# A change to a kernel

A Trainium2 kernel in raw Bass. Each change is traced through the code before it is run; then its result is given, and at the end why.

## The inputs

From the reference program:

~~~python
D_MODEL = 2048
BATCH = 1
SEQ = 256
DEPTH = 1
MEM_LEN = 256
MEM_HEADS = 4
MEM_HEAD_DIM = D_MODEL // MEM_HEADS
BLOCK_Q = 128
SB_HEADS = 8
SB_HEAD_DIM = D_MODEL // 16
SB_WIDTH = SB_HEADS * SB_HEAD_DIM
DIFF_HEADS = 8
DIFF_V_DIM = D_MODEL // 16
DIFF_QK_DIM = DIFF_V_DIM // 2
DIFF_Q_WIDTH = DIFF_HEADS * 2 * DIFF_QK_DIM
DIFF_WIDTH = DIFF_HEADS * DIFF_V_DIM
MIX_WIDTH = SB_WIDTH + DIFF_WIDTH
IN_SPLITS = (SB_WIDTH, SB_WIDTH, SB_WIDTH, DIFF_Q_WIDTH, DIFF_Q_WIDTH, DIFF_WIDTH)
IN_WIDTH = sum(IN_SPLITS)
ROPE_DIM = DIFF_QK_DIM // 4
ROPE_THETA = 500000.0
PEER_HEADS = 8
N_KEYS = 128
N_EXPERTS = N_KEYS * N_KEYS
PEER_TOPK = 16
PEER_QUERY_DIM = 256
PEER_HALF = PEER_QUERY_DIM // 2
PEER_TOKEN_BLOCK = 128
LN_EPS = 1e-5
RMS_EPS = 1e-6
DEEPNORM_ALPHA = (2 * DEPTH) ** 0.25
DEEPNORM_BETA = (8 * DEPTH) ** -0.25
kernel_name = "hybrid_stickbreak_diffattn_peer_deepnorm"
_drawn_inputs = setup_inputs
def setup_inputs(seed: int = 0) -> dict:
    key = jax.random.key(seed)
    ks = jax.random.split(key, 24)
    f32 = jnp.float32
    beta = DEEPNORM_BETA
    nrm = lambda k, shape: jax.random.normal(k, shape, dtype=f32)
    col_scale = jnp.concatenate([jnp.ones((2 * SB_WIDTH,), f32), beta * jnp.ones((SB_WIDTH,), f32),
                                 jnp.ones((2 * DIFF_Q_WIDTH,), f32), beta * jnp.ones((DIFF_WIDTH,), f32)])
    mkv_scale = jnp.concatenate([jnp.ones((D_MODEL,), f32), beta * jnp.ones((D_MODEL,), f32)])
    return {
        "x": nrm(ks[0], (BATCH, SEQ, D_MODEL)),
        "mem": nrm(ks[1], (BATCH, MEM_LEN, D_MODEL)),
        "w_in": nrm(ks[2], (DEPTH, D_MODEL, IN_WIDTH)) * (D_MODEL ** -0.5) * col_scale,
        "sb_norm_gain": 1.0 + 0.02 * nrm(ks[3], (DEPTH, SB_HEADS, SB_HEAD_DIM)),
        "df_lambda": 0.1 * nrm(ks[4], (DEPTH, 4, DIFF_QK_DIM)),
        "df_subln_gain": 1.0 + 0.02 * nrm(ks[5], (DEPTH, DIFF_V_DIM)),
        "w_o": nrm(ks[6], (DEPTH, MIX_WIDTH, D_MODEL)) * (MIX_WIDTH ** -0.5) * beta,
        "ln1_gain": 1.0 + 0.02 * nrm(ks[7], (DEPTH, D_MODEL)),
        "ln1_bias": 0.02 * nrm(ks[8], (DEPTH, D_MODEL)),
        "w_mq": nrm(ks[9], (DEPTH, D_MODEL, D_MODEL)) * (D_MODEL ** -0.5),
        "w_mkv": nrm(ks[10], (DEPTH, D_MODEL, 2 * D_MODEL)) * (D_MODEL ** -0.5) * mkv_scale,
        "w_mo": nrm(ks[11], (DEPTH, D_MODEL, D_MODEL)) * (D_MODEL ** -0.5) * beta,
        "ln2_gain": 1.0 + 0.02 * nrm(ks[12], (DEPTH, D_MODEL)),
        "ln2_bias": 0.02 * nrm(ks[13], (DEPTH, D_MODEL)),
        "w_pq": nrm(ks[14], (DEPTH, D_MODEL, PEER_HEADS * PEER_QUERY_DIM)) * (D_MODEL ** -0.5),
        "peer_sub_keys": nrm(ks[15], (DEPTH, 2, N_KEYS, PEER_HALF)) * (PEER_HALF ** -0.5),
        "peer_u": nrm(ks[16], (DEPTH, N_EXPERTS, D_MODEL)) * (D_MODEL ** -0.5),
        "peer_v": nrm(ks[17], (DEPTH, N_EXPERTS, D_MODEL)) * beta,
        "ln3_gain": 1.0 + 0.02 * nrm(ks[18], (DEPTH, D_MODEL)),
        "ln3_bias": 0.02 * nrm(ks[19], (DEPTH, D_MODEL)),
    }
def setup_inputs(seed=0):
    import zlib
    import numpy as np
    out = dict(_drawn_inputs(seed))
    spreads = {}
    factors = {'df_lambda': 3.234,
     'ln3_gain': 23.036,
     'ln3_bias': 23.541,
     'df_subln_gain': 2.676,
     'sb_norm_gain': 2.927}
    for name, (base, spread) in spreads.items():
        noise = np.random.default_rng([zlib.crc32(name.encode()), seed]).standard_normal(out[name].shape)
        drawn = base * np.exp(spread * noise) if base else spread * noise
        out[name] = __import__('jax').numpy.asarray(drawn.astype(out[name].dtype))
    for name, factor in factors.items():
        out[name] = (out[name] * factor).astype(out[name].dtype)
    return out
~~~

## The kernel

This version passes the check below. Parts that the changes do not touch are left out, as marked.

~~~python
import math
from collections import namedtuple
from contextlib import ExitStack
import concourse.bass as bass
from concourse import mybir
F32 = mybir.dt.float32
F32R = mybir.dt.float32r
U32 = mybir.dt.uint32
ALU = mybir.AluOpType
ACT = mybir.ActivationFunctionType
AX_X = mybir.AxisListType.X
P = 128
# ... lines 13 to 21 left out
        self.eng, self.sem, self.base, self.n = eng, sem, 0, 0
# ... lines 23 to 25 left out
    def wait(self, but=0):
# ... lines 27 to 33 left out
def layer_program(nc, x, mem, w_in, sb_gain, df_lambda, df_gain, w_o, ln1_g, ln1_b, w_mq, w_mkv,
                  w_mo, ln2_g, ln2_b, w_pq, sub_keys, peer_u, peer_v, ln3_g, ln3_b, rope, out):
    D = x.shape[2]
    NT = x.shape[1] // P
    T = NT * P
    KB = D // P
    SK = 2
    NS = KB // SK
# ... lines 42 to 47 left out
    NKEY = sub_keys.shape[2]
    TOPK = 16
    MH = 4
    MB = KB // MH
    SB_SCALE, DF_SCALE, M_SCALE = DH ** -0.5, QD ** -0.5, (D // MH) ** -0.5
    assert (P, T, KB, NP) == (DH, 2 * P, 16, 4) and NKEY == P and PH == SBH == 8
    x_rows = x[0].rearrange("(t p) n -> p t n", p=P)
    mem_rows = mem[0].rearrange("(t p) n -> p t n", p=P)
    out_rows = out[0].rearrange("(t p) n -> p t n", p=P)
    gates_dram = nc.dram_tensor("gates_scratch", (P * P * T,), F32, kind="Internal").ap()
    x2_dram = nc.dram_tensor("x2_scratch", (P, NT * D), F32, kind="Internal").ap()
    picked_dram = nc.dram_tensor("x2_picked_scratch", (16, D), F32, kind="Internal").ap()
    gates_by_one = gates_dram.rearrange("(e one) -> e one", one=1)
    gates_by_expert = gates_dram.rearrange("(e t) -> e t", t=T)
    with ExitStack() as ctx:
        def sb(name, cols, dt=F32):
            return ctx.enter_context(nc.sbuf_tensor(name, [P, cols], dt))
        def sem(name):
            return ctx.enter_context(nc.semaphore(name))
        RC = NT * D
        RAW, SPLIT = 8, 4
        SC = SK * BANK
        base = -(-nc.sbuf_base // 32) * 32
        TEMPS = 5632
        MASKS = 3 * P + T
        arena = sb("arena", 7 * RC + (RAW + 2 * SPLIT) * SC + TEMPS + MASKS + SBW)
        def at(name, col, cols, dt=F32):
            return nc.alloc_sbuf_tensor_at(name, [P, cols], dt, offset=base + 4 * col)
        RING = (RAW + 2 * SPLIT) * SC
# ... lines 77 to 83 stand in the diff
        ta = at("temps", TA, TEMPS)
        ta_parts = at("temp_parts", TA, TEMPS, F32R)
        sbg = at("sb_gains", TA + TEMPS, SBW)
        masks = at("masks", TA + TEMPS + SBW, MASKS)
        before, neg_after, neg_ones = [masks[:, n * P:(n + 1) * P] for n in range(3)]
        causal = masks[:, 3 * P:3 * P + T]
        split_ring = at("split_ring", RAW * SC, 2 * SPLIT * SC, F32R)
        def blocks(r):
            return r[:, :].rearrange("p (k t) -> p k t", k=KB)
        def rows(r):
            return r[:, :].rearrange("p (t n) -> p t n", t=NT)
        def parts(hi, lo):
            return [[r[:, k * T:(k + 1) * T] for k in range(KB)] for r in (hi, lo)]
        def mixed_rest(k):
            kind, b, hh = k // SBH, k % SBH // 2, k % 2
            c = kind * D + hh * SBW + b * T
            return p3[:, c:c + T]
        xT = memT = parts(p0, p4)
# ... lines 102 to 107 stand in the diff
            return r1[:, n * 4 * T:(n + 1) * 4 * T].rearrange("p (b t) -> p b t", b=4)
        sb_v, df_v = rows(r2)[:, :, 0:SBW], rows(r2)[:, :, SBW:D]
        z1 = rows(r0)
        x1 = rows(r2)
        df_qk = rows(r3)
        gain_b, bias_b = r4[:, 0:D], r4[:, D:2 * D]
        x_in, mkT, x2 = rows(r5), blocks(r5), rows(r5)
        mem_in, mv, key_scores = rows(r6), rows(r6), rows(r6)
        def slots(r, n, first=0):
            return [r[:, (first + s) * SC:(first + s + 1) * SC] for s in range(n)]
        raw, w_hi, w_lo = slots(ring, RAW), slots(split_ring, SPLIT), slots(split_ring, SPLIT, SPLIT)
        UW = KB // 2 * P
        US = 3
        UNITS = 2 * NKEY
        SEARCHES = NT * PH
        EARLY = 3
        SPREAD = SEARCHES - EARLY
        PER = 18
        PICKED = 16
        GROUPED = P // PICKED
        ET = T - PICKED
        LINES = 2 * P * PICKED // P
        LINE_FROM, SUM_FROM, LINE_STEP = 20, 132, 3
        DOTS_AT, GELU_QUAD, WEIGH_AT = 116, 30, 126
        TURN_AT, RESIDUAL_AT = 174, 245
        u_raw = [at(f"u_raw{s}", HOME[5] + s * UW, UW) for s in range(US)]
        u_t = [at(f"u_turned{s}", HOME[5] + (US + s) * UW, UW) for s in range(US)]
# ... lines 135 to 140 stand in the diff
        PAIR, OUT_T = 2 * ET, T
        r0_end, r1_end, r5_end = HOME[0] + RC, HOME[1] + RC, HOME[5] + RC
        v_raw = [at("v_raw0", HOME[0] + 2 * HALF, HALF), at("v_raw1", HOME[5] + HALF, HALF),
                 at("v_raw2", HOME[5], HALF), at("v_raw3", HOME[1] + 2 * HALF, HALF)]
        v_hi = [at("v_hi0", HOME[5] + 2 * HALF, HALF, F32R), at("v_hi1", HOME[3] + 2 * HALF, HALF, F32R)]
        v_lo = [at("v_lo0", TA + TEMPS + SBW // 2, HALF, F32R), at("v_lo1", HOME[3] + 3 * HALF, HALF, F32R)]
        e_pair = [at("e_pair0", TA + 4096, 2 * PAIR, F32R), at("e_pair1", r5_end - HALF, 2 * PAIR, F32R)]
        g_pair = [at(f"g_pair{s}", r0_end - HALF + s * PAIR, PAIR) for s in range(2)]
        by_block = lambda a: a.rearrange("p (b t) -> p b t", b=2)
        e_hi = [by_block(e[:, :])[:, :, 0:ET] for e in e_pair]
        e_lo = [by_block(e[:, :])[:, :, ET:PAIR] for e in e_pair]
        out_t = [[at("first_out_t0", r0_end - HALF, HALF), at("first_out_t1", r1_end - HALF, HALF)],
                 [at(f"second_out_t{n}", 5 * RC + n * HALF, HALF) for n in range(2)]]
        out_turned = at("out_turned", 2 * RC, 2 * HALF)
        dumped = at("dumped", 5 * RC + 2 * HALF, HALF)
        x2_back, y_out = rows(at("x2_back", 0, RC)), rows(at("y_out", RC, RC))
        ends = at("last_gain_bias", 2 * RC, 2 * D)
        gain3_b, bias3_b = ends[:, 0:D], ends[:, D:2 * D]
        lines = [r3[:, 0:D], ta[:, 0:D], ta[:, D:2 * D]]
        x2_lines = line_sum = r1[:, 0:D]
        held_hi, held_lo = [[at(f"held_{n}{j}", 3 * RC + (2 * j + m) * HALF, HALF, F32R) for j in range(HELD_V)]
# ... lines 162 to 168 left out
        ident = sb("ident", P)
        rope_cs = sb("rope_cs", NT * 2 * ROT)
        dfg = sb("dfg", DH)
        keysT = sb("keysT", 2 * NKEY)
# ... lines 173 to 198 left out
        keys_in = ta[:, 0:2 * NKEY]
# ... lines 200 to 222 left out
        ps = ctx.enter_context(nc.psum_tensor("ps", [P, 8, BANK], F32))
        def bank(b, n=1):
# ... lines 225 to 234 left out
        qk_copied = sem("qk_copied")
        roped = sem("roped")
        k_staged, df_staged = sem("k_staged"), sem("df_staged")
        z_ready, dfT_ready, dfT_copied = sem("z_ready"), sem("dfT_ready"), sem("dfT_copied")
        e_ready, sp_ready = sem("e_ready"), sem("sp_ready")
        s_ready, stick_ready = sem("s_ready"), sem("stick_ready")
        smax_ready, p_ready, wexp_in, wexp_out = sem("smax_ready"), sem("p_ready"), sem("wexp_in"), sem("wexp_out")
        w_ready, pw_ready = sem("w_ready"), sem("pw_ready")
        o_ready, pT_ready, pT_copied = sem("o_ready"), sem("pT_ready"), sem("pT_copied")
        ss_ready, ms_ready, rms_ready, o_normed = sem("ss_ready"), sem("ms_ready"), sem("rms_ready"), sem("o_normed")
        do_ready, oT_ready, oT_hi, oT_copied = sem("do_ready"), sem("oT_ready"), sem("oT_hi"), sem("oT_copied")
        z_landed, gb_landed = sem("z_landed"), sem("gb_landed")
        var_ready, rstd_ready, x_ready = sem("var_ready"), sem("rstd_ready"), sem("x_ready")
        cs_ready, cmax_ready, cp_ready, cn_ready = sem("cs_ready"), sem("cmax_ready"), sem("cp_ready"), sem("cn_ready")
        cT_ready, cT_copied = sem("cT_ready"), sem("cT_copied")
        co_ready, co_hi, co_copied = sem("co_ready"), sem("co_hi"), sem("co_copied")
        keys_landed, keysT_ready, keysT_copied = sem("keys_landed"), sem("keysT_ready"), sem("keysT_copied")
        ks_ready, ks_copied = sem("ks_ready"), sem("ks_copied")
        spilled, x2_spilled, x2_landed = sem("spilled"), sem("x2_spilled"), sem("x2_landed")
        zeros_set, zeroed, g_added = sem("zeros_set"), sem("zeroed"), sem("g_added")
        sc_ready, top_ready, ntop_ready, gexp_ready = sem("sc_ready"), sem("top_ready"), sem("ntop_ready"), sem("gexp_ready")
        gsum_ready, gate_ready, idx_ready = sem("gsum_ready"), sem("gate_ready"), sem("idx_ready")
# ... lines 257 to 262 stand in the diff
        v_used, row_done = sem("v_used"), sem("row_done")
        tile_done, tile_copied, tile_taken = sem("tile_done"), sem("tile_copied"), sem("tile_taken")
        out_turned_ready, first_out_landed, half_z_done = sem("out_turned_ready"), sem("first_out_landed"), sem("half_z_done")
        pick_ready, pick_landed, x2_lines_landed = sem("pick_ready"), sem("pick_landed"), sem("x2_lines_landed")
        line_folded, pad_set = sem("line_folded"), sem("pad_set")
        line_landed = [sem(f"line_landed{s}") for s in range(3)]
        line_used, line_acted, line_weighed = sem("line_used"), sem("line_acted"), sem("line_weighed")
        waited, waited_dve = sem("waited"), sem("waited_dve")
        z_done, sum_done, mean_done, square_done = sem("z_done"), sem("sum_done"), sem("mean_done"), sem("square_done")
        y_ready, y_stored = sem("y_ready"), sem("y_stored")
        idle_tile_set = sem("idle_tile_set")
        PS = 2 * NS
        IN_PAIRS = w_in.shape[2] // (2 * BANK)
        MKV0 = IN_PAIRS
        WO0 = MKV0 + w_mkv.shape[2] // (2 * BANK)
        MQ0 = WO0 + NP // 2
        MO0 = MQ0 + NP // 2
        PQ0 = MO0 + NP // 2
        BODIES = SBH // 2
        CREDIT = 2
        HELD = 3
        QUERY_LOADS = PQ0 * (PS // RAW)
        block = ctx.enter_context(nc.Block())
        @block.sync
        def _(sp):
# ... lines 288 to 309 left out
            def load_query_weights(pair, js):
                rows_of = w_pq[0].rearrange("(m q k s) n -> m q s k n", m=2, q=4, k=KB // 2)
# ... lines 312 to 325 left out
            def load_u(i, h, slot):
                src = peer_u[0][bass.ds(i * P, P), h * (D // 2):(h + 1) * (D // 2)]
                src = src.rearrange("(c r) (q x) -> q r c x", c=4, q=4)
                for q in range(4):
                    dst = u_raw[slot][32 * q:32 * q + 32, :].rearrange("p (c x) -> p c x", c=4)
                    sp.dma_start(dst, src[q]).then_inc(u_landed[slot], 16)
# ... lines 332 to 347 left out
            def load_gates(pair, b):
                src = gates_by_expert[bass.ds(pair * 2 * P, 2 * P), 0:ET].rearrange("(b p) t -> p b t", b=2)
                sp.dma_start(by_block(g_pair[b][:, :]), src).then_inc(g_landed[b], 16)
            def load_v(block, h, slot):
                sp.dma_start(v_raw[slot][:, :], peer_v[0][bass.ds(block * P, P), h * HALF:(h + 1) * HALF])\
                    .then_inc(v_landed[slot], 16)
# ... lines 354 to 363 left out
            sp.wait_ge(u_used, UNITS)
            load_v(3, 0, 3)
            def load_pair_of_blocks(pair, h, b, gates):
                n = pair * 2 + h * NKEY
# ... lines 368 to 389 left out
        def _(pe):
            def turn(src, group, nth):
                if nth >= 4:
                    pe.wait_ge(turned_taken, nth - 3)
                for k in (2 * group, 2 * group + 1):
                    for t in range(NT):
                        c = (k % 2) * T + t * P
                        m = nc.tensor.transpose(ps[:, 4 + nth % 4, c:c + P], src[:, t, k * P:(k + 1) * P], ident[:, :])
                m.then_inc(turned, 1)
            def part_products(kind, w, parts_of, nth, b0, opens=False, closes=False):
                for k in range(SK):
                    kk = nth * SK + k
                    first, last = kk == 0 and opens, kk == KB - 1 and closes
                    for nb in range(NT if kind == "rows" else 4):
                        for n, a in enumerate(parts_of):
                            if kind == "rows":
                                m = nc.tensor.matmul(ps[:, b0 + nb, :], a[kk][:, nb * P:(nb + 1) * P],
                                                     w[:, k * BANK:(k + 1) * BANK], start=first and n == 0, stop=last)
                            else:
                                m = nc.tensor.matmul(ps[:, b0 + nb // 2, (nb % 2) * T:(nb % 2 + 1) * T],
                                                     w[:, k * BANK + nb * P:k * BANK + (nb + 1) * P], a[kk],
                                                     start=first and nb % 2 == 0 and n == 0, stop=last and nb % 2 == 1,
                                                     skip_group_check=True)
# ... lines 413 to 423 left out
            def joined_slices(js, pair, b0):
                for j in js:
# ... lines 426 to 428 left out
                    for k in range(SK):
                        kk = j % NS * SK + k
                        for nb in range(4):
                            nc.tensor.matmul(ps[:, b0 + nb, :].rearrange("p (m t) -> p m t", m=2),
                                             w_hi[j % SPLIT][:, k * BANK + nb * P:k * BANK + (nb + 1) * P],
                                             x_lo_hi[:, :, kk * T:(kk + 1) * T], start=kk == 0, stop=False,
                                             skip_group_check=True)
                    pe.wait_ge(lo_ready, pair * PS + j + 1)
                    for k in range(SK):
                        kk = j % NS * SK + k
                        for nb in range(4):
                            m = nc.tensor.matmul(ps[:, b0 + nb, T:2 * T],
                                                 w_lo[j % SPLIT][:, k * BANK + nb * P:k * BANK + (nb + 1) * P],
                                                 xT[0][kk], start=False, stop=kk == KB - 1, skip_group_check=True)
                    m.then_inc(w_used, 1)
            def last_panel(pair, acts, flip):
# ... lines 445 to 449 left out
                for t in range(NT):
                    for j in ends:
                        hi, lo = w_hi[j % SPLIT], w_lo[j % SPLIT]
                        for k in range(SK):
                            kk = j % NS * SK + k
                            a_hi, a_lo = acts[0][kk], acts[1][kk]
                            for n, (a, w) in enumerate(((a_hi, hi), (a_hi, lo), (a_lo, hi))):
                                m = nc.tensor.matmul(ps[:, b0 + t, :], a[:, t * P:(t + 1) * P],
                                                     w[:, k * BANK:(k + 1) * BANK], start=False,
                                                     stop=kk == KB - 1 and n == 2)
# ... lines 460 to 500 left out
            def attention_body(b, kind):
# ... lines 502 to 514 left out
                for hh in range(2):
                    for q in range(2):
                        for t in range(NT):
                            m = nc.tensor.transpose(ps[:, 4 + hh, (q * NT + t) * P:(q * NT + t + 1) * P],
                                                    df_st[:, t, q, hh * P:(hh + 1) * P], ident[:, :])
# ... lines 520 to 536 left out
                for hh in range(2):
                    pe.wait_ge(sp_ready, b * 2 + hh + 1)
                    nc.tensor.matmul(ps[:, 2 + hh, 0:ZC], neg_after[:, :], sp_z[hh], start=True, stop=False,
                                     skip_group_check=True)
                    nc.tensor.matmul(ps[:, 2 + hh, P:T], neg_ones[:, :], sp_z[hh][:, T:ZC], start=False, stop=True,
                                     skip_group_check=True).then_inc(stick_ready, 1)
# ... lines 543 to 553 left out
                for hh in range(2):
                    pe.wait_ge(pw_ready, b * 2 + hh + 1)
                    for c, src in enumerate((s_t0[:, 2 * hh, :], s_t1[hh][:, 0, 0:P], s_t1[hh][:, 0, P:T])):
                        m = nc.tensor.transpose(ps[:, 4 + hh, c * P:(c + 1) * P], src, ident[:, :])
# ... lines 558 to 570 left out
                for c in range(4):
                    m = nc.tensor.transpose(ps[:, 2, c * P:(c + 1) * P], sb_n[:, c, :], ident[:, :])
# ... lines 573 to 575 left out
                for c in range(4):
                    m = nc.tensor.transpose(ps[:, 7, c * P:(c + 1) * P], df_n[:, c, :], ident[:, :])
# ... lines 578 to 587 left out
            keep_clock(7, p1, 14, BANK)
            def turn_norm(src, nth, done, pair, acts):
                def turn_group(g):
                    pe.wait_ge(x_ready, done + g + 1)
# ... lines 592 to 618 left out
            def turn_shares(h):
# ... lines 620 to 622 left out
                for m_t in range(NT):
                    for t in range(NT):
                        m = nc.tensor.transpose(ps[:, h, m_t * T + t * P:m_t * T + (t + 1) * P],
                                                c_p[:, h, t, m_t * P:(m_t + 1) * P], ident[:, :])
# ... lines 627 to 644 left out
            for g in range(KB // 2):
# ... lines 646 to 648 left out
            for pair in range(MO0, MO0 + NP // 2):
                for s in range(2):
# ... lines 651 to 654 left out
                    elif pair < MO0 + NP // 2 - 1 or s == 0:
                        panel("rows", s, pair, coT, flip=1)
                    else:
                        last_panel(pair, coT, 1)
            pe.wait_ge(keys_landed, 16)
            for n in range(2):
                m = nc.tensor.transpose(ps[:, 7, n * P:(n + 1) * P], keys_in[:, n * NKEY:(n + 1) * NKEY], ident[:, :])
            m.then_inc(keysT_ready, 1)
            keep_clock(6, p1, 13, BANK)
            pe.wait_ge(keysT_copied, 1)
            turn_norm(x2, 24, 8, PQ0, x2T)
            def key_products(pair, s):
                pe.wait_ge(proj_taken, pair * 2 + s + 1 + CREDIT)
                pe.wait_ge(ks_copied, pair * 2 + s - 2 * PQ0 + CREDIT - 1)
                for t in range(NT):
                    for n in range(4):
                        m = nc.tensor.matmul(ps[:, 4 + 2 * s + t, n * P:(n + 1) * P], pq_st[s][:, n, t * P:(t + 1) * P],
                                             keysT[:, (n % 2) * NKEY:(n % 2 + 1) * NKEY], start=True, stop=True)
                m.then_inc(ks_ready, 1)
            for pair in range(PQ0, PQ0 + NP // 2):
                if pair > PQ0:
                    slices("cols", range(1), pair, x2T, 0, 1)
                    key_products(pair - 1, 1)
                    slices("cols", range(1, NS), pair, x2T, 0, 1)
# ... lines 679 to 696 stand in the diff
                    split_unit(i, h, (2 * b + h) % US, b)
# ... lines 698 to 704 stand in the diff
                    split_block(b, b % 3)
            with pe.Fori(1, SPREAD) as m:
                for b in range(PER // 2):
                    split_block(m * (PER // 2) + b, b % 3)
            done = SPREAD * PER // 2
            with pe.Fori(0, (NKEY - done) // 3) as m:
                for b in range(3):
# ... lines 712 to 717 stand in the diff
                                        skip_group_check=True)
            def lo_tile(slot, e, b, tile):
                return nc.tensor.matmul(ps[:, tile, 0:ET], v_lo[slot][:, tile * P:(tile + 1) * P],
                                        e_pair[e][:, b * PAIR:b * PAIR + ET], start=False, stop=False,
                                        skip_group_check=True)
            def half_block(n, e, b):
                pe.wait_ge(v_hi_ready, n + 1)
                for tile in range(8):
                    hi_tile(b, e, b, tile)
                pe.wait_ge(v_lo_ready, n + 1)
                for tile in range(8):
                    m = lo_tile(b, e, b, tile)
                m.then_inc(v_used, 1)
            def pair_of_blocks(pair, e):
                pe.wait_ge(e_lo_ready, pair + 1)
                for b in range(2):
                    half_block(pair * 2 + b, e, b)
            def first_of_first_pass():
                pe.wait_ge(e_lo_ready, 1)
                pe.wait_ge(v_hi_ready, 1)
                pe.wait_ge(gelu_ready, NKEY - 2 + HELD)
                for tile in (2, 3, 4, 5, 6, 7, 0, 1):
                    if tile < 2:
                        pe.wait_ge(gelu_ready, NKEY - 1 + tile + HELD)
                    hi_tile(0, 0, 0, tile, start=True)
                pe.wait_ge(v_lo_ready, 1)
                for tile in range(8):
                    m = lo_tile(0, 0, 0, tile)
                m.then_inc(v_used, 1)
            def last_of_pass(h, n, e):
                pe.wait_ge(v_lo_ready, n + 1)
                for tile in range(8):
                    hi_tile(1, e, 1, tile)
                    m = lo_tile(1, e, 1, tile)
                    if tile < 7:
                        m.then_inc(tile_done, 1)
                m.then_inc(v_used, 1)
            def first_of_second_pass(n):
                pe.wait_ge(e_lo_ready, PASS_PAIRS + 1)
                for first in (0, 4):
                    pe.wait_ge(v_hi_ready, n + 1)
                    for tile in range(first, first + 4):
                        pe.wait_ge(tile_taken, tile + 1)
                        hi_tile(0, 0, 0, tile, start=True)
                    pe.wait_ge(v_lo_ready, n + 1)
                    for tile in range(first, first + 4):
# ... lines 764 to 773 left out
            half_block(NKEY - 2, 1, 0)
            last_of_pass(0, NKEY - 1, 1)
            first_of_second_pass(NKEY)
            half_block(NKEY + 1, 0, 1)
# ... lines 778 to 785 left out
            def held_products(t, q, j, start):
                e_at = slice(t * P, (t + 1) * P)
                hi, lo = [r[j][:, q * BANK:(q + 1) * BANK] for r in (held_hi, held_lo)]
                for n, (e, v) in enumerate(((held_e_hi, hi), (held_e_hi, lo), (held_e_lo, hi))):
                    nc.tensor.matmul(ps[:, 2 * t + q, :], e[:, j, e_at], v, start=start and n == 0, stop=False,
                                     skip_group_check=True)
            def add_turned(t, q):
                for k in range(4):
                    tile = out_t[1][q][:, k * OUT_T + t * P:k * OUT_T + (t + 1) * P]
                    m = nc.tensor.matmul(ps[:, 2 * t + q, k * P:(k + 1) * P], tile, ident[:, :], start=False, stop=False,
                                         skip_group_check=True)
# ... lines 797 to 812 left out
        def _(act):
# ... lines 814 to 819 left out
            def copy_turned(dst, nth, groups):
                for g in groups:
                    act.wait_ge(turned, nth + g + 1)
                    nc.scalar.activation(dst[:, g * 2 * T:(g + 1) * 2 * T], ps[:, 4 + (nth + g) % 4, :],
                                         ACT.Copy).then_inc(turned_hi, 1)
            def copy_turned_norm(nth, pair):
                for g in range(8):
                    act.wait_ge(turned, nth + g + 1)
                    nc.scalar.activation(p1[:, g * 2 * T:(g + 1) * 2 * T], ps[:, 4 + g % 4, :], ACT.Copy)\
# ... lines 829 to 831 left out
            def split_hi(pair, js, start=False):
                for j in js:
                    nth = pair * (PS // RAW) + j // RAW + 1
                    if isinstance(pair, int) and nth > QUERY_LOADS:
# ... lines 836 to 840 left out
                    nc.scalar.activation(w_hi[j % SPLIT], raw[j % RAW], ACT.Copy).then_inc(hi_ready, 1)
            def take(kind, dst, col, pair, s, b0):
                act.wait_ge(w_used, pair * PS + (s + 1) * NS)
                if kind == "rows":
                    nc.scalar.activation(dst[:, :, bass.ds(col, BANK)], ps[:, b0:b0 + 2, :],
                                         ACT.Copy).then_inc(proj_taken, 1)
                else:
                    nc.scalar.activation(dst[:, bass.ds(col, 2 * BANK)], bank(b0, 2), ACT.Copy).then_inc(proj_taken, 1)
# ... lines 849 to 871 left out
            for pair in range(2):
# ... lines 873 to 875 left out
                for s in range(2):
                    split_hi(pair, range(4 + 8 * s if pair + s else 8, 11 + 8 * s))
                    act.wait_ge(w_used, pair * PS + (s + 1) * NS)
                    nc.scalar.activation(qk_tiles(2 * pair + s), ps[:, 4 * s:4 * s + 4, 0:T], ACT.Copy).then_inc(qk_copied, 1)
# ... lines 880 to 894 left out
            def attention_body(b, kind):
                for hh in range(2):
                    act.wait_ge(dfT_ready, b * 2 + hh + 1)
                    nc.scalar.activation(dfT[hh], ps[:, 4 + hh, :], ACT.Copy).then_inc(dfT_copied, 1)
                pair = b + MKV0
                for hh in range(2):
                    act.wait_ge(z_ready, b * 2 + hh + 1)
                    for dst, src, func, scale in ((e_z[hh], ps[:, 2 + hh, 0:ZC], ACT.Copy, SB_SCALE),
# ... lines 903 to 930 left out
                for hh in range(2):
                    act.wait_ge(pT_ready, b * 2 + hh + 1)
                    nc.scalar.activation(pT[hh], ps[:, 4 + hh, 0:ZC], ACT.Copy).then_inc(pT_copied, 1)
# ... lines 934 to 940 left out
                nc.scalar.activation(p1[:, bass.ds(b * 2 * T, 2 * T)], ps[:, 2, :], ACT.Copy).then_inc(oT_hi, 1)
                split_hi(pair, range(16, 19))
                act.wait_ge(oT_ready, b * 2 + 2)
                nc.scalar.activation(p1[:, bass.ds(b * 2 * T + SBH * T, 2 * T)], ps[:, 7, :],
                                     ACT.Copy).then_inc(oT_hi, 1)
# ... lines 946 to 966 left out
            def copy_shares(h):
                act.wait_ge(cT_ready, h + 1)
                nc.scalar.activation(c_pT[:, h, :, :], ps[:, h, :].rearrange("p (m q) -> p m q", m=NT),
                                     ACT.Copy).then_inc(cT_copied, 1)
# ... lines 971 to 976 left out
            for g in range(KB // 2):
                act.wait_ge(co_ready, g + 1)
                nc.scalar.activation(p1[:, g * 2 * T:(g + 1) * 2 * T], ps[:, 4 + g % 4, :], ACT.Copy)\
# ... lines 980 to 983 left out
            nc.scalar.activation(keysT[:, :], ps[:, 7, 0:2 * NKEY], ACT.Copy).then_inc(keysT_copied, 1)
            copy_turned_norm(24, PQ0)
            def copy_scores(n, tk, panels=NP):
                act.wait_ge(ks_copied, panels + CREDIT)
                nc.scalar.activation(tk.sc, r6[:, bass.ds(n * 2 * NKEY, 2 * NKEY)], ACT.Copy).then_inc(sc_ready, 1)
            def gate_exps(n, tk):
                act.wait_ge(top_ready, n + 1)
                nc.scalar.activation(tk.ntop, tk.top[:, 0:1], ACT.Copy, scale=-1.0).then_inc(ntop_ready, 1)
                act.wait_ge(ntop_ready, n + 1)
                nc.scalar.activation(tk.top, tk.top, ACT.Exp, bias=tk.ntop, accum_out=tk.gsum).then_inc(gexp_ready, 1)
            def gate_shares(n, tk):
                act.wait_ge(gexp_ready, n + 1)
                act.wait_ge(gsum_ready, n + 1)
                nc.scalar.activation(gate_all[:, bass.ds(n * TOPK, TOPK)], tk.top, ACT.Copy, scale=tk.gsum).then_inc(gate_ready, 1)
            def unit_hi(u, slot):
                act.wait_ge(u_turned, u + 1)
                nc.scalar.activation(u_hi[slot][:, :], u_t[slot][:, :], ACT.Copy).then_inc(u_hi_ready, 1)
            for i in range(NP // 2):
                def take_scores(s):
                    act.wait_ge(ks_ready, i * 2 + s + 1)
                    nc.scalar.activation(key_scores[:, :, bass.ds((i * 2 + s) * BANK, BANK)],
                                         ps[:, 4 + 2 * s:6 + 2 * s, :], ACT.Copy).then_inc(ks_copied, 1)
                def take_queries(s):
# ... lines 1007 to 1009 left out
                    nc.scalar.activation(pq_st[s].rearrange("p b t -> p (b t)"), bank(2 * s, 2),
                                         ACT.Copy).then_inc(proj_taken, 1)
# ... lines 1012 to 1017 left out
                    split_hi(PQ0, range(12, 18))
                    gate_exps(0, tk_first)
                    copy_scores(1, tk_first, 1)
                    split_hi(PQ0, [18])
                    take_queries(1)
                    split_hi(PQ0, [19])
                    take_scores(1)
                    gate_shares(0, tk_first)
                    split_hi(PQ0, range(20, 24))
                else:
                    gate_exps(1, tk_first)
                    copy_scores(2, tk_first, 2)
                    split_hi(PQ0 + i, range(8, 11))
                    take_queries(0)
                    gate_shares(1, tk_first)
                    split_hi(PQ0 + i, [11])
                    take_scores(0)
                    split_hi(PQ0 + i, range(12, 15))
                    gate_exps(2, tk_first)
                    split_hi(PQ0 + i, [15])
                    gate_shares(2, tk_first)
                    for u in range(US):
# ... lines 1040 to 1054 stand in the diff
                gate_shares(m + EARLY, tk_last)
            act.preload_act_table_set("gelu_and_others")
            done = SPREAD * PER
            with act.Fori(0, (UNITS - 4 - done) // 6) as n:
# ... lines 1059 to 1066 stand in the diff
                    act.wait_ge(e_scaled, scaled)
                nc.scalar.activation(e_hi[pair % 2], by_block(E[:, bass.ds(col, PAIR)]), ACT.Copy).then_inc(e_hi_ready, 1)
            def v_part(n, landed, slot, used=None):
                act.wait_ge(v_landed[slot], landed)
                if used is not None:
                    act.wait_ge(v_used, used)
                nc.scalar.activation(v_hi[n % 2][:, :], v_raw[slot][:, :], ACT.Copy).then_inc(v_hi_ready, 1)
            def four_halves(quad, h, first, parts):
                for m in range(4):
                    v_part(m, quad * 16 + (16 + first * 16), m, quad * 4 + (first * 4 + m - 1))
                    if m % 2 == 1 and m // 2 < parts:
                        pair = m // 2 + 1
                        here = first * 2 + pair
                        expert_parts(quad * (2 * PAIR) + (here - h * PASS_PAIRS) % PASS_PAIRS * PAIR, pair,
                                     None if h else quad * 2 + (here + 1))
            def copy_tiles(h, tiles):
                for tile in tiles:
                    if tile < 7:
                        act.wait_ge(tile_done, h * 7 + tile + 1)
                    else:
                        act.wait_ge(v_used, (NKEY, FREE_V)[h])
                    dst = out_t[h][tile // 4][:, tile % 4 * OUT_T:tile % 4 * OUT_T + ET]
# ... lines 1089 to 1094 stand in the diff
            v_part(1, 16, 1)
            expert_parts(PAIR, 1, 2)
            v_part(2, 16, 2, 1)
            v_part(3, 16, 3, 2)
            expert_parts(2 * PAIR, 2, 3)
            QUADS = PASS_PAIRS // 2
            with act.Fori(0, GELU_QUAD - 1) as quad:
                four_halves(quad, 0, 1, 2)
            act.wait_ge(line_used, LINES // 2 + 1)
            nc.scalar.activation(line_act, line_dot, ACT.Gelu).then_inc(line_acted, 1)
            with act.Fori(0, QUADS - 1 - GELU_QUAD) as quad:
                four_halves(quad, 0, GELU_QUAD, 2)
            four_halves(0, 0, QUADS - 1, 1)
            act.wait_ge(v_used, NKEY - 2)
            expert_parts(0, PASS_PAIRS)
            v_part(0, QUADS * 16 + 16, 0, NKEY - 1)
            copy_tiles(0, range(8))
            for m in range(1, 4):
                v_part(m, QUADS * 16 + 16, m, NKEY + m - 1)
                if m % 2:
                    expert_parts((m + 1) // 2 * PAIR, (m + 1) // 2)
            with act.Fori(0, QUADS - 3) as quad:
                four_halves(quad, 1, QUADS + 1, 2)
            def held_expert_parts(p):
                first = (PASS_PAIRS - HELD_V // 2 + p) * PAIR
                nc.scalar.activation(held_e_hi[:, 2 * p:2 * p + 2, 0:ET],
                                     E[:, first:first + PAIR].rearrange("p (b t) -> p b t", b=2),
                                     ACT.Copy).then_inc(e_hi_ready, 1)
            def held_v_part(j):
                act.wait_ge(v_landed[j], HALVES // 4 * 16)
                nc.scalar.activation(held_hi[j][:, :], v_raw[j][:, :], ACT.Copy).then_inc(v_hi_ready, 1)
# ... lines 1126 to 1137 left out
            nc.scalar.activation(dumped[:, :], y_out[:, 0, 0:HALF], ACT.Copy, accum_out=row_sums[:, 0:1]).then_inc(sum_done, 1)
            for q in range(2):
                act.wait_ge(z_done, q + 1)
                nc.scalar.activation(ps[:, 4 + q, :], y_out[:, 0, HALF + q * BANK:HALF + (q + 1) * BANK], ACT.Copy,
# ... lines 1142 to 1147 left out
        def _(pool):
            steps = Steps(pool, pool_step)
            pool.sem_inc(o_normed, CREDIT)
            for dst, v in ((ident, 0.0), (before, 1.0), (neg_after, -1.0), (neg_ones, -1.0), (causal, 0.0)):
# ... lines 1152 to 1154 left out
            steps.did(pool.affine_select(out=ident[:, :], in_=ident[:, :], compare_op=ALU.not_equal, fill=1.0,
# ... lines 1156 to 1286 left out
            for held in (held_e_hi, held_e_lo):
                m = pool.memset(held[:, :, ET:T].bitcast(F32), 0.0)
# ... lines 1289 to 1296 left out
        def _(dve):
# ... lines 1298 to 1383 left out
            def attention_body(b):
# ... lines 1385 to 1416 left out
                for hh in range(2):
                    p2 = (s_t0[:, 2 * hh + 1, :], s_t1[hh][:, 1, :])
                    p1 = (s_t0[:, 2 * hh, :], s_t1[hh][:, 0, :])
# ... lines 1420 to 1423 left out
                    for n in range(2):
                        c = 4 * n + 2 * hh
                        m = nc.vector.scalar_tensor_tensor(out=p1[n], in0=p1[n], scalar=rsum[:, c:c + 1], in1=p2[n],
# ... lines 1427 to 1436 left out
            def mixed_rests(b, kind, src_bank):
                dve.wait_ge(oT_hi, b * 2 + kind + 1)
                nc.vector.tensor_tensor(mixed_lo[:, kind, :, bass.ds(b * T, T)],
                                        ps[:, src_bank, :].rearrange("p (h t) -> p h t", h=2),
                                        p1[:, bass.ds(b * 2 * T + kind * SBH * T, 2 * T)].bitcast(F32)
# ... lines 1442 to 1478 left out
            def norm(z, dst, nth, turned_before, pair):
# ... lines 1480 to 1509 left out
                for g in range(8):
                    if g < 7:
                        normalize(g + 1)
                    turned_lo((p1, p3), turned_before, [g])
# ... lines 1514 to 1540 left out
            for g in range(KB // 2):
                hi, lo = [r[:, g * 2 * T:(g + 1) * 2 * T] for r in (p1, p3)]
# ... lines 1543 to 1546 left out
            def turn_unit(u, slot, nth, held=True):
                dve.wait_ge(u_landed[slot], nth * 64)
                if held:
                    dve.wait_ge(u_used, u - (US - 1))
                nc.vector.transpose(u_t[slot][:, :].rearrange("p (k c r) -> p c k r", k=KB // 2, c=4),
                                    u_raw[slot][:, :].rearrange("p (c k s) -> p c k s", c=4, k=KB // 2)).then_inc(u_turned, 1)
            def unit_lo(u, slot):
                dve.wait_ge(u_hi_ready, u + 1)
                nc.vector.tensor_tensor(u_lo[slot][:, :], u_t[slot][:, :], u_hi[slot][:, :].bitcast(F32),
                                        ALU.subtract).then_inc(u_lo_ready, 1)
            def search(n, tk, gap):
                both = [slice(s * NKEY, (s + 1) * NKEY) for s in range(2)]
# ... lines 1559 to 1576 left out
                if not isinstance(n, int) or n > 0:
# ... lines 1578 to 1605 left out
                steps.did(nc.vector.scalar_tensor_tensor(out=tk.idxf, in0=tk.picked[:, 0:16], scalar=float(NKEY),
# ... lines 1607 to 1628 left out
            def turn_and_lo(k, m, order=lambda: None):
                u = US + k
                turn_unit(m * PER + u, u % US, m * (PER // US) + (u // US + 1))
                order()
                unit_lo(m * PER + (u - 1), (u - 1) % US)
            def spread_search(m, tk):
                for k in range(PER - 15):
                    turn_and_lo(k, m)
                turn_and_lo(PER - 15, m, lambda: dve.wait_ge(sc_ready, m + (EARLY + 1)))
                search(m + EARLY, tk, lambda k: turn_and_lo(PER - 15 + k, m, steps.wait))
# ... lines 1639 to 1645 left out
            done = SPREAD * PER
            with dve.Fori(0, (UNITS - 4 - done) // 6) as n:
                for k in range(6):
                    u = done + US + k
# ... lines 1650 to 1660 left out
            def expert_rest(pair):
# ... lines 1662 to 1666 left out
                else:
                    hi, lo = [r[:, 2 * held:2 * held + 2, 0:ET] for r in (held_e_hi, held_e_lo)]
# ... lines 1669 to 1675 left out
            def take_tiles(h, tiles):
                for tile in tiles:
                    dve.wait_ge(tile_copied, h * 8 + tile + 1)
                    dst = out_t[h][tile // 4][:, tile % 4 * OUT_T:tile % 4 * OUT_T + ET]
                    nc.vector.tensor_tensor(dst, dst, ps[:, tile, 0:ET], ALU.add).then_inc(tile_taken, 1)
            def clear_pads(h):
                for r in out_t[h]:
                    steps.did(nc.vector.memset(r[:, :].rearrange("p (k t) -> p k t", k=4)[:, :, ET:OUT_T], 0.0))
# ... lines 1684 to 1694 left out
            def add_half(n):
                c, q = divmod(n, 2)
                slot = (LINES // 2 + c) % 3
                if q == 0:
                    dve.wait_ge(line_landed[slot], (LINES // 2 + c) // 3 * 16 + 16)
# ... lines 1700 to 1704 left out
                if c == 0:
                    m = nc.vector.tensor_scalar(line_sum[:, part], lines[slot][:, part], line_dot[:, 0:1], None, ALU.mult)
                else:
                    m = nc.vector.scalar_tensor_tensor(out=line_sum[:, part], in0=lines[slot][:, part],
# ... lines 1709 to 1756 left out
            dve.wait_ge(gelu_ready, NKEY - 1 + HELD)
            scale(1)
            for pair in range(PAIRS - HELD_V // 2):
                for n in (2 * pair, 2 * pair + 1):
                    if n not in (0, NKEY):
                        v_rest(n)
                    if n % 2 == 0 and 0 < pair < PASS_PAIRS - 1:
                        if pair == PASS_PAIRS - 2:
                            dve.wait_ge(gelu_ready, NKEY + HELD)
# ... lines 1766 to 1770 left out
                    if n == NKEY - 1:
                        take_tiles(0, range(2))
                        v_rest(NKEY)
# ... lines 1774 to 1846 left out
~~~

## The check

Each version is built for the chip and then run in the instruction-level simulator with its race detector on. The run must end, and the outputs must be finite and agree with the reference within bounds. A version can fail by a data race, a semaphore race, a deadlock, NaN or inf, wrong values, a read of memory that it has not written, or a refusal by the build. The simulator fills memory that was never written with NaN and refuses most reads of bytes that still belong to an earlier tile.

## Change 1, to the kernel above

~~~diff
--- before.py
+++ after.py
@@ -77,7 +77,8 @@
         HOME = {n: RING + s * RC for s, n in enumerate((2, 4, 6, 0, 1, 3, 5))}
         TA = RING + 7 * RC
         r0, r1, r2, r3, r4, r5, r6 = [at(f"region{n}", HOME[n], RC) for n in range(7)]
-        p1, p3 = [at(f"parts{n}", HOME[n], RC, F32R) for n in (1, 3)]
+        p1_to_3 = at("parts1_to_3", HOME[1], 2 * RC, F32R)[:, :]
+        p1, p3 = p1_to_3[:, 0:RC], p1_to_3[:, RC:2 * RC]
         p4_to_0 = at("parts4_to_0", HOME[4], HOME[0] + RC - HOME[4], F32R)[:, :]
         p4, p0 = p4_to_0[:, 0:RC], p4_to_0[:, 2 * RC:3 * RC]
         ring = at("weight_ring", 0, RING)
@@ -102,6 +103,7 @@
         x_lo_hi = p4_to_0.rearrange("p (m n) -> p m n", m=3)[:, 0:3:2, :]
         mixedT = [parts(p1, p3)[0], [mixed_rest(k) for k in range(KB)]]
         x1T = coT = x2T = parts(p1, p3)
+        x2_hi_lo = p1_to_3.rearrange("p (m n) -> p m n", m=2)
         mixed_lo = p3[:, :].rearrange("p (m h n) -> p m h n", m=2, h=2)
         cqT = blocks(r0)
         def qk_tiles(n):
@@ -135,6 +137,8 @@
         u_lo = [at(f"u_lo{s}", HOME[5] + (US + s) * UW, UW, F32R) for s in range(US)]
         u_hi = [at(f"u_hi{s}", HOME[5] + (2 * US + s) * UW, UW, F32R) for s in range(US)]
         E = at("experts", 0, NKEY * ET)
+        x_rest = at("x_rest", TA + 5120, ET, F32R)
+        ident_parts = at("ident_parts", TA + TEMPS - P, P, F32R)
         HALF = D // 2
         HALVES, FREE_V, HELD_V = 2 * NKEY, 2 * NKEY - 4, 4
         PASS_PAIRS, PAIRS = NKEY // 2, NKEY
@@ -257,6 +261,7 @@
         u_landed = [sem(f"u_landed{s}") for s in range(US)]
         u_turned, u_hi_ready, u_lo_ready, u_used = sem("u_turned"), sem("u_hi_ready"), sem("u_lo_ready"), sem("u_used")
         gelu_ready = sem("gelu_ready")
+        rest_ready, rest_copied, hidden_ready = sem("rest_ready"), sem("rest_copied"), sem("hidden_ready")
         g_landed, e_scaled = [sem(f"g_landed{s}") for s in range(2)], sem("e_scaled")
         v_landed = [sem(f"v_landed{s}") for s in range(4)]
         e_hi_ready, e_lo_ready, v_hi_ready, v_lo_ready = sem("e_hi_ready"), sem("e_lo_ready"), sem("v_hi_ready"), sem("v_lo_ready")
@@ -679,18 +684,27 @@
                 slices("cols", range(8, 10), pair, x2T, 1, 1)
                 key_products(pair, 0)
                 slices("cols", range(10, 16), pair, x2T, 1, 1)
-            def split_unit(i, h, slot, b):
-                def half_sums(u, halves, done):
-                    for k in range(KB // 2):
-                        kk = h * (KB // 2) + k
-                        for n in halves:
-                            m = nc.tensor.matmul(ps[:, b, 0:ET], u[:, k * P:(k + 1) * P], x2T[n][kk][:, 0:ET],
-                                                 start=not done and kk == 0 and n == 0, stop=done and kk == KB - 1)
-                    return m
+            def add_rest(i, b):
+                pe.wait_ge(rest_copied, i + 1)
+                nc.tensor.matmul(ps[:, b, 0:ET], ident_parts[:, :], x_rest[:, :], start=False, stop=True,
+                                 skip_group_check=True).then_inc(hidden_ready, 1)
+            def split_unit(i, h, slot, b, rest_before=True):
                 pe.wait_ge(u_hi_ready, i * 2 + (h + 1))
-                half_sums(u_hi[slot], (0, 1), False)
+                for k in range(KB // 2):
+                    kk = h * (KB // 2) + k
+                    m = nc.tensor.matmul(ps[:, b, 0:2 * ET].rearrange("p (m t) -> p m t", m=2),
+                                         u_hi[slot][:, k * P:(k + 1) * P], x2_hi_lo[:, :, kk * T:kk * T + ET],
+                                         start=kk == 0, stop=False, skip_group_check=True)
+                if h == 1:
+                    m.then_inc(rest_ready, 1)
+                elif rest_before:
+                    add_rest(i - 1, (b - 1) % 3)
                 pe.wait_ge(u_lo_ready, i * 2 + (h + 1))
-                half_sums(u_lo[slot], (0,), True).then_inc(u_used, 1)
+                for k in range(KB // 2):
+                    kk = h * (KB // 2) + k
+                    m = nc.tensor.matmul(ps[:, b, 0:ET], u_lo[slot][:, k * P:(k + 1) * P], x2T[0][kk][:, 0:ET],
+                                         start=False, stop=False, skip_group_check=True)
+                m.then_inc(u_used, 1)
             def split_block(i, b):
                 pe.wait_ge(gelu_ready, i + 1)
                 for h in range(2):
@@ -698,7 +712,7 @@
             for b in range(PER // 2):
                 if b == 0:
                     pe.wait_ge(gelu_ready, 1)
-                    split_unit(0, 0, 0, 0)
+                    split_unit(0, 0, 0, 0, rest_before=False)
                     key_products(PQ0 + NP // 2 - 1, 1)
                     split_unit(0, 1, 1, 0)
                 else:
@@ -712,6 +726,7 @@
                     split_block(m * 3 + (done + b), b)
             for i in range(NKEY - (NKEY - done) % 3, NKEY):
                 split_block(i, i % 3)
+            add_rest(NKEY - 1, (NKEY - 1) % 3)
             def hi_tile(slot, e, b, tile, start=False):
                 return nc.tensor.matmul(ps[:, tile, 0:PAIR], v_hi[slot][:, tile * P:(tile + 1) * P],
                                         e_pair[e][:, b * PAIR:(b + 1) * PAIR], start=start, stop=False,
@@ -1040,15 +1055,23 @@
                         unit_hi(u, u)
                     take_queries(1)
                     take_scores(1)
+            def copy_rest(i, b):
+                act.wait_ge(rest_ready, i + 1)
+                if not isinstance(i, int) or i > 0:
+                    act.wait_ge(hidden_ready, i)
+                nc.scalar.activation(x_rest[:, :], ps[:, b, ET:2 * ET], ACT.Copy).then_inc(rest_copied, 1)
             def take_hidden(i, b):
-                act.wait_ge(u_used, i * 2 + 2)
+                act.wait_ge(hidden_ready, i + 1)
                 nc.scalar.activation(E[:, bass.ds(i * ET, ET)], ps[:, b, 0:ET], ACT.Gelu).then_inc(gelu_ready, 1)
+            nc.scalar.activation(ident_parts[:, :], ident[:, :], ACT.Copy)
             act.preload_act_table_set("gelu_and_others")
             with act.Fori(0, SPREAD) as m:
                 copy_scores(m + EARLY, tk_last)
                 for b in range(PER // 2):
                     for h in range(2):
                         unit_hi(m * PER + (3 + 2 * b + h), (2 * b + h) % US)
+                        if h == 0:
+                            copy_rest(m * (PER // 2) + b, b % 3)
                     take_hidden(m * (PER // 2) + b, b % 3)
                     if b == 5:
                         gate_exps(m + EARLY, tk_last)
@@ -1059,8 +1082,11 @@
                 for b in range(3):
                     for h in range(2):
                         unit_hi(n * 6 + (done + 3 + 2 * b + h), (2 * b + h) % US)
+                        if h == 0:
+                            copy_rest(n * 3 + (done // 2 + b), b)
                     take_hidden(n * 3 + (done // 2 + b), b)
             unit_hi(UNITS - 1, (UNITS - 1) % US)
+            copy_rest(NKEY - 2, (NKEY - 2) % 3)
             take_hidden(NKEY - 2, (NKEY - 2) % 3)
             def expert_parts(col, pair, scaled=None):
                 if scaled is not None:
@@ -1089,6 +1115,7 @@
                     nc.scalar.activation(dst, ps[:, tile, ET:PAIR], ACT.Copy).then_inc(tile_copied, 1)
             act.wait_ge(u_turned, UNITS)
             v_part(0, 16, 0)
+            copy_rest(NKEY - 1, (NKEY - 1) % 3)
             act.wait_ge(u_used, UNITS - 1)
             expert_parts(0, 0, 1)
             take_hidden(NKEY - 1, (NKEY - 1) % 3)
~~~

### Trace

1. The hunks, in order.
 - `p1_to_3` spans HOME[1] and HOME[3]; `p1`, `p3` become its slices.
 - `x2_hi_lo` is a two-part view of that span.
 - `x_rest` (240 columns at TA+5120) and `ident_parts` (128 columns at TA+5504) are new F32R temporaries.
 - Semaphores `rest_ready`, `rest_copied`, `hidden_ready` are added.
 - `split_unit` now writes 480 columns of banks 0 to 2 with the high weights, and 240 with the low. `add_rest` adds columns 240:480 back through an identity matmul.
 - Block 0 has `rest_before=False`; a last `add_rest(NKEY - 1, ...)` is appended.
 - ACT gains `copy_rest` and the `ident_parts` copy; `take_hidden` waits on `hidden_ready`.
 - Calls to `copy_rest` are put into both loops and the tail.

2. Is the joined view contiguous? The HOME order is 2,4,6,0,1,3,5, so regions 1 and 3 are slots 4 and 5. RC = 2*2048 = 4096 and KB*T = 16*256 = 4096. Thus `x2_hi_lo[:, 0, kk*T:...]` is the high part and index 1 the low part. The old names keep the same bytes.

3. Are the operands legal and in bounds? ET = 256-16 = 240, so one output is 480 fp32, 1920 bytes of a 2048-byte bank. The moving operand is [128, 2, 240], the same form as in `joined_slices`. ACT reads PSUM and writes SBUF in `copy_rest`, which it may do. `x_rest` ends at TA+5360; `ident_parts` ends at TA+5632, the end of TEMPS. `e_pair0` ends at TA+5056 and the line buffers at TA+4096. The search temporaries stand in left-out lines, so no overlap can be shown there.

4. Is the arithmetic complete? High matmuls leave u_hi*x_hi in columns 0:240 and u_hi*x_lo in 240:480. Low matmuls add u_lo*x_hi to 0:240. `add_rest` adds columns 240:480 to 0:240. `start=kk == 0` fires only at h = 0, k = 0, clearing the bank's bits once; later matmuls set or add. These are the same three products as before.

5. Who fills `ident_parts` first? ACT copies it before its SPREAD loop; the first `add_rest(0, 0)` waits `rest_copied` 1, raised by a later ACT instruction. The Trainium skill gives ScalarE a strict FIFO queue, and that increment comes from the later activation itself. `x_rest` is written by that same activation. Reuse of `x_rest` is held by `act.wait_ge(hidden_ready, i)`, met only after `add_rest(i-1)` has read it.

6. Can the three new waits close a cycle? First trip: units 0, 1, 2 have their high parts. ACT's `unit_hi(3)` needs `u_turned` 4, hence `u_used` 1, and unit 0 needs nothing new. `copy_rest(0)` needs the high matmuls of unit 1, available. `unit_hi(4)` needs `u_used` 2, again free of `add_rest`. `take_hidden(0)` needs `add_rest(0)`, which PE reaches after the high matmuls of unit 2; that high part exists. Middle, block i: `take_hidden(i)` needs the high part of unit 2i+2, while ACT has already issued unit 2i+4. PE's `gelu_ready` wait of i+1 has the credit HELD = 3, asking for blocks to i-3. No cycle.

7. Last trips: done = 13*9 = 117 blocks; PE's loop takes 117 to 125 and then 126 and 127. ACT's loop count is (256-4-234)//6 = 3, also 117 to 125. The tail has `copy_rest(126)`, `take_hidden(126)`, then `copy_rest(127)` before `take_hidden(127)`. PE adds 126 inside block 127 and 127 at the end. Banks agree: 126%3 = 0, 127%3 = 1. At b = 0 in a loop, `(b - 1) % 3` is 2; the previous trip ended in bank 2 (8%3, and b = 2 in the short loop). Counts balance.

8. What does PE do in the bank while `copy_rest` reads it? At h = 1 PE attaches `m.then_inc(rest_ready, 1)` to the last high matmul, then waits `u_lo_ready` and issues eight low matmuls into `ps[:, b, 0:ET]`. ACT's `copy_rest` waits `rest_ready` i+1 and reads `ps[:, b, ET:2 * ET]`. Block 0: both are in bank 0, all partitions, columns 0:240 written and 240:480 read. The columns are disjoint, yet the bank is the same.

9. Does another wait order those two? Before `copy_rest(0)` ACT has waited `u_turned` 4. `turn_unit(3)` waits `u_used >= 1`, which proves unit 0 finished, not unit 1. The low matmuls of unit 1 raise `u_used` to 2, and ACT learns of that only at `unit_hi(4)`, which follows `copy_rest(0)`. In the other direction, the low matmuls wait only on `u_lo_ready` 2, which comes from DVE and does not follow `rest_copied` 1. The next PE wait on `rest_copied` is in `add_rest`, after the low matmuls. So nothing orders them, and the same holds for every i: `unit_hi(2i+3)` reaches only `u_used` 2i+1. At the tail, `copy_rest(127)` precedes `act.wait_ge(u_used, UNITS - 1)`, and even that wait covers only 255 units, so block 127 is open too.

10. What does such an overlap mean? The Trainium skill's PSUM page states that a TensorE write and a ScalarE read of one bank and quadrant at once raise a collision even at disjoint columns, and gives the rule to guard by bank and quadrant. The old `take_hidden` waited `u_used` i*2+2, the end of all matmuls in the bank; this early read has no such wait. Whether they overlap in time depends on the high matmuls against DVE's turn and ACT's `unit_hi` work, so a schedule could miss it in one block, yet there are 128 blocks.

11. The remaining neighbours: `take_hidden(i)` reads bank i%3 after `hidden_ready` i+1, while PE works in the next bank; reuse three blocks later is held by `gelu_ready`. `key_products` between units 0 and 1 writes banks 6 and 7. `hi_tile` on tiles 0 and 1 waits the last two gelus; tile 2's block 125 is covered by `NKEY - 2 + HELD`. These close.

12. Weighing: values and counts hold, and no cycle appears. The single open place is the ACT read of columns 240:480 against the PE's low matmuls in the same bank, unordered in every block. The forecast is a PSUM bank conflict reported as a data race; the doubt left is whether disjoint columns in one bank are reported, or meet in time.

Verdict before the run: it fails with a data race (chance of passing: 30 in 100).

### Result

The version failed with a data race.

~~~text
PsumBankConflict: PSUM bank conflict (core 0): Activation READ(ps) and the earlier PE WRITE(ps) both use PSUM bank 0, partitions 0-31, and nothing orders them: the earlier instruction is PE instruction #5244 and engine Activation is only synchronized with PE instructions through #5236.
Prior Instruction I-6554 :  PE Matmult out=[dt.float32@ps_set:[[4096, 128], [1, 240]]] in=[dt.float32r@parts1_to_3_56_set+3840:[[8192, 128], [1, 240]], dt.float32r@u_lo1_71_set+896:[[1024, 128], [1, 128]]] start_tensor_calc=False stop_tensor_calc=False tile_size=(128, 128) tile_position=(0, 0)  update:S[u_used]++1
Current Instruction I-9468 : ACT Activation wait:S[hidden_ready]>=R[Activation_tmp_9462] out=[dt.float32r@x_rest_77_set:[[240, 128], [1, 240]]] in=[dt.float32@ps_set+240:[[4096, 128], [1, 240]], 0, 1, 0] func=ActivationFunctionType.Copy  update:S[rest_copied]++1
~~~

## Trying a fix

Steps 8 and 9 found it. PE #5244 is unit 1's last low matmul (`u_lo1` at 896, `x_hi` at 3840, raising `u_used`); `rest_ready`, eight matmuls earlier, takes ACT only to #5236. Every `copy_rest` needs the bank's whole count, `u_used` 2i+2, as `take_hidden` once waited.

~~~diff
--- before.py
+++ after.py
@@ -262,5 +262,5 @@
         u_turned, u_hi_ready, u_lo_ready, u_used = sem("u_turned"), sem("u_hi_ready"), sem("u_lo_ready"), sem("u_used")
         gelu_ready = sem("gelu_ready")
-        rest_ready, rest_copied, hidden_ready = sem("rest_ready"), sem("rest_copied"), sem("hidden_ready")
+        rest_copied, hidden_ready = sem("rest_copied"), sem("hidden_ready")
         g_landed, e_scaled = [sem(f"g_landed{s}") for s in range(2)], sem("e_scaled")
         v_landed = [sem(f"v_landed{s}") for s in range(4)]
@@ -696,7 +696,5 @@
                                          u_hi[slot][:, k * P:(k + 1) * P], x2_hi_lo[:, :, kk * T:kk * T + ET],
                                          start=kk == 0, stop=False, skip_group_check=True)
-                if h == 1:
-                    m.then_inc(rest_ready, 1)
-                elif rest_before:
+                if h == 0 and rest_before:
                     add_rest(i - 1, (b - 1) % 3)
                 pe.wait_ge(u_lo_ready, i * 2 + (h + 1))
@@ -1057,5 +1055,5 @@
                     take_scores(1)
             def copy_rest(i, b):
-                act.wait_ge(rest_ready, i + 1)
+                act.wait_ge(u_used, i * 2 + 2)
                 if not isinstance(i, int) or i > 0:
                     act.wait_ge(hidden_ready, i)
@@ -1116,7 +1114,7 @@
             act.wait_ge(u_turned, UNITS)
             v_part(0, 16, 0)
-            copy_rest(NKEY - 1, (NKEY - 1) % 3)
             act.wait_ge(u_used, UNITS - 1)
             expert_parts(0, 0, 1)
+            copy_rest(NKEY - 1, (NKEY - 1) % 3)
             take_hidden(NKEY - 1, (NKEY - 1) % 3)
             v_part(1, 16, 1)
~~~

Each copy now follows all matmuls of its block, and `add_rest` still follows the copy. In the loops the following `unit_hi(2i+4)` already needs `u_used` 2i+2 through `turn_unit`, so no cycle is added. The tail's wait for 256 stands after `expert_parts(0, 0, 1)`, where `take_hidden` used to wait. The doubt left is a left-out temporary under `x_rest` or `ident_parts`, which the first fault may have hidden. Chance of passing: 80 in 100.

The patched version passed the check.

The pass confirms that waiting for every matmul of the block cures the conflict; the patched version was not run on a chip. The patch gives up the overlap of `copy_rest` with the low matmuls of its own block, but keeps the joined product and `add_rest`. Moving the last `copy_rest` behind `expert_parts(0, 0, 1)` was not tested alone, so its need is not proven. The doubt over left-out temporaries produced no failure.

## Why change 1 failed

The PSUM page of the Trainium skill gives the rule: a TensorE write and a ScalarE read must be kept apart by bank and quadrant, even at disjoint columns. Before the change `take_hidden` was ScalarE's only read of a block's hidden sums and waited for the `u_used` count that closes its block.

The same page measures collisions with wrong reads on trn2, so a chip is at risk whenever the accesses overlap; this kernel was not run there.

The trace in hindsight. Steps 8 and 9 decided it, and both hold. The counts of steps 3 and 7 recompute: 13*9 = 117 blocks, both short loops run 3 trips to block 125, and `e_pair0` ends at 4096+960 = 5056.

The first result settles the doubt left in step 12: disjoint columns of one bank are reported, and the checker asks for ordering rather than an observed overlap.

Step 3 leaves the search temporaries open because their lines are left out. The patched version keeps `x_rest` and `ident_parts` at the same addresses and passes, so the check found no harmful overlap there. Step 6's credit of HELD rests on an increment not printed; `NKEY - 2 + HELD` supports it, and the patched version ran to its end.

To carry over. When a change lets ScalarE or VectorE access part of a PSUM bank on an earlier semaphore, list every later TensorE write into the same bank and 32-partition quadrants. Check that the access waits for it, or that it waits for the access as `add_rest` does through `rest_copied`, whatever columns they touch.
